# A change to a kernel

A Trainium2 kernel in raw Bass. Each change is traced through the code before it is run; then its result is given, and at the end why.

## The inputs

From the reference program:

~~~python
D_MODEL = 1024
BATCH = 1
SEQ = 1024
DEPTH = 1
CHUNK = 64
PLE_DIM = 256
EPS = 1e-6
A_HEADS = 4
A_DK = 128
A_DV = 128
A_WIDTH = A_HEADS * A_DV
B_HEADS = 8
B_HD = 64
B_WIDTH = B_HEADS * B_HD
B_LEFT_CHUNKS = 8
B_BAND = (B_LEFT_CHUNKS + 1) * CHUNK
MAX_REL = 128
N_REL = 2 * MAX_REL + 1
D_FF = ((8 * D_MODEL // 3 + 255) // 256) * 256
IN_SIZES = (A_HEADS * A_DK, A_HEADS * A_DK, A_WIDTH, A_WIDTH,
            B_WIDTH, B_WIDTH, B_WIDTH,
            D_MODEL, D_MODEL)
D_IN = sum(IN_SIZES)
DEPTH_2 = 2
N_A = max(1, DEPTH_2 // 2)
N_B = DEPTH_2 - N_A
D_RNN = 1280
RNN_BLOCKS = 10
RNN_BW = D_RNN // RNN_BLOCKS
CONV_WIDTH = 4
LRU_C = 8.0
N_HEADS = 8
QK_NOPE = 128
QK_ROPE = 64
V_DIM = 128
KV_RANK = 256
Q_RANK = 384
ROPE_THETA = 10000.0
Q_BLOCK = 128
ATTN_SCALE = (QK_NOPE + QK_ROPE) ** -0.5
_drawn_inputs = setup_inputs
def setup_inputs(seed=0):
    out = dict(first_inputs(seed))
    for name, value in second_inputs(seed + 1).items():
        if name != "x":
            out[name + "_2"] = value
    return out
def setup_inputs(seed=0):
    import zlib
    import numpy as np
    out = dict(_drawn_inputs(seed))
    spreads = {}
    factors = {'norm_mix_g': 6.799,
     'hgrn_onorm_g': 8.0,
     'attn_qnorm_g': 8.0,
     'attn_knorm_g': 8.0,
     'attn_rel_bias': 6.69,
     'norm_ffn_g': 6.873,
     'norm_ple_g': 8.0,
     'norm_a_2': 6.205,
     'b_rg_2': 8.0,
     'b_ig_2': 8.0,
     'norm_kv_2': 8.0,
     'kv_norm_2': 8.0,
     'norm_b_2': 8.0,
     'q_norm_2': 8.0,
     'final_norm_2': 2.838}
    for name, (base, spread) in spreads.items():
        noise = np.random.default_rng([zlib.crc32(name.encode()), seed]).standard_normal(out[name].shape)
        drawn = base * np.exp(spread * noise) if base else spread * noise
        out[name] = __import__('jax').numpy.asarray(drawn.astype(out[name].dtype))
    for name, factor in factors.items():
        out[name] = (out[name] * factor).astype(out[name].dtype)
    return out
~~~

## The kernel

This version passes the check below. Parts that the changes do not touch are left out, as marked.

~~~python
import numpy as np
from contextlib import ExitStack
import concourse.bass as bass
from concourse import mybir
F32 = mybir.dt.float32
F32R = mybir.dt.float32r
ACT = mybir.ActivationFunctionType
ALU = mybir.AluOpType
AX = mybir.AxisListType
P = 128
D = 1024
S = 1024
HALF = 512
EPS = 1e-6
DC = D // P
# ... lines 16 to 23 left out
SCALE_C = float((128 + 64) ** -0.5)
NEG = -1e30
LEVELS = (64, 32, 16, 8, 4, 2, 1)
NT = S // P
# ... lines 28 to 41 left out
STAGE = {}
# ... lines 43 to 53 left out
K_UNIT = STAGE["uqr0"][0]
# ... lines 55 to 109 left out
def half_of(h):
    return slice(h * HALF, (h + 1) * HALF)
# ... lines 112 to 127 left out
def await_at_least(eng, semaphore, count):
    if not isinstance(count, int) or count > 0:
        eng.wait_ge(semaphore, count)
def fused_kernel(nc, a):
    ctx = ExitStack()
    with ctx:
        def sem(name):
            return ctx.enter_context(nc.semaphore(name))
        BASE = (nc.sbuf_base + 31) // 32 * 32
        REG = 32768
        def at(name, shape, off, dt=F32):
            return nc.alloc_sbuf_tensor_at(name, shape, dt, offset=BASE + off)
        def R(r, kib=0):
            return r * REG + kib * 1024
# ... lines 142 to 164 left out
        ps = ctx.enter_context(nc.psum_tensor("ps", [P, 8, HALF], F32))
# ... lines 166 to 201 left out
        blocks = {p: [at(f"h_ffn_{name}_{part}", [P, 4, HALF], R(r, k + 8 * i), F32R) for i, part in enumerate(("high", "low"))]
                  for p, name, r, k in ((1, "first_early", 0, 0), (2, "second_early", 0, 16), (5, "first_change", 1, 0), (3, "second_late", 1, 16),
                                        (6, "corner", 3, 0), (7, "late_change", 3, 16), (4, "corner_less_early", 4, 0))}
        raw_blocks = {p: at(f"h_ffn_{name}_raw", [P, 4, HALF], R(r, k + 8)) for p, name, r, k in
                      ((5, "first_change", 1, 0), (6, "corner", 3, 8), (7, "late_change", 3, 16), (4, "corner_less_early", 4, 0))}
        late_staged = at("w_staged_late", [P, 2, 1024], R(4, 16))
        slot_late = [at(f"w_{n}_late", [P, HALF], R(4, k), F32R) for n, k in (("high", 24), ("low", 26))]
        sums = at("weight_sums", [P, 2, HALF], R(4, 28))
        first_sums, corner_terms_sb = at("weight_sums_first", [P, 2, HALF], MISC + 16384), at("corner_terms", [P, 2, HALF], R(4, 28))
        gate_sq, first_copy, up_late = sq[:, 0], sq[:, 1, 0:HALF], sq[:, 1, HALF:S]
# ... lines 212 to 223 left out
        conv = at("rnn_conv", [P, S], MISC + 4096)
        convH, convL = at("rnn_conv_high", [P, S], MISC + 8192, F32R), at("rnn_conv_low", [P, S], R(4, 16), F32R)
        r_buf = at("rnn_r", [P, S], MISC + 12288)
        i_buf = at("rnn_i", [P, S], MISC + 16384)
        w_ri = at("rnn_gate_weights", [P, RB, 2 * P], R(4, 20))
        w_riH, w_riL = [at(f"rnn_gate_weights_{n}", [P, 2 * P], R(4, k), F32R) for n, k in (("high", 30), ("low", 31))]
# ... lines 230 to 236 left out
        k_rope = at("k_rope", [P, S], R(1, 24))
        rotate = at("rope_rotate", [P, P], R(1, 28))
        causal = at("causal_mask", [P, P], R(1, 28) + 512)
        causal_r = at("causal_mask_r", [P, P], R(1, 30), F32R)
        cos_sin = at("cos_sin", [P, 2, S], R(4, 24))
        latent_squares = at("latent_squares", [P, S], R(4, 28))
        cgate = full("mla_gate", 0)
        k_nopeH, k_nopeL = full("k_nope_high", 2, F32R, 0, 2), full("k_nope_low", 2, F32R, 8, 2)
        q_nopeH, q_nopeL = full("q_nope_high", 2, F32R, 16, 2), full("q_nope_low", 2, F32R, 24, 2)
        q_ropeS = full("q_rope_split", 3, F32R, 0, 2)
        v_mla = [at(f"v_mla{k}", [P, NT, 2 * P], R(*place)) for k, place in enumerate(((3, 8), (4, 16)))]
# ... lines 248 to 253 stand in the diff
        x5 = full("x_last", 3)
        out_sb = full("x_out", 4)
        s_load = [sem(f"unit_loaded{j}") for j in range(2)]
        s_value_load = sem("value_columns_loaded")
        s_split = sem("unit_split")
        s_mm = sem("tile_done")
        s_free = [sem(f"bank{b}_read") for b in range(4)]
# ... lines 261 to 272 left out
        s_bsq, s_bsum, s_bln, s_brstd, s_bn = [sem(f"head_norm_{n}") for n in ("square", "sum", "ln", "rstd", "done")]
# ... lines 274 to 295 left out
        s_c2, s_cs, s_crstd, s_cw, s_cwh, s_cwl = [sem(f"latent_{n}") for n in ("square", "sum", "rstd", "chain", "high", "low")]
        s_rot, s_kr, s_cg = sem("k_rotated"), sem("k_rope_chain"), sem("mla_gate_silu")
        s_rotq, s_rqe, s_qready = [sem(f"q_rope_{n}") for n in ("rotated", "chain", "ready")]
        s_pread, s_normed = sem("mla_projection_read"), sem("mla_probs_normed")
        s_krH, s_krL, s_qrH, s_qrL = [sem(f"{n}_rope_{part}") for n in "kq" for part in ("high", "low")]
        s_qnH = sem("nope_high")
        s_y7h, s_y7l = sem("mla_y_high"), sem("mla_y_low")
        class Continued:
            def __init__(self, semaphore, start):
                self.semaphore, self.start = semaphore, start
            def at(self, count):
                return self.semaphore, self.start + count
        weight_sum, weight_low = Continued(s_lD, 28), Continued(s_kb, 4)
        weight_high, copied = Continued(s_lE, 28), Continued(s_hOe, 16)
        product_done, result_read, result_scaled = Continued(s_hO, 16), Continued(s_lP, 36), Continued(s_lQ, 28)
# ... lines 311 to 316 stand in the diff
        block = ctx.enter_context(nc.Block())
        def base(stage):
            u0, t0, n, T, C = STAGE[stage]
            return u0, t0, n * T, MM_PER_UNIT // (2 * T)
        def mm_count(stage, item, h):
# ... lines 322 to 357 left out
        def _(sp):
# ... lines 359 to 399 left out
            def load_pair(n):
                if n == 1:
                    sp.wait_ge(s_mm, MM_PER_UNIT * FF_UNIT)
# ... lines 403 to 409 left out
            def store_act(m):
                sp.wait_ge(s_act, 2 * m + 2)
                sp.dma_start(act_scratch(m), tmp[:]).then_inc(act_stored.semaphore, 16)
# ... lines 413 to 435 left out
            for u in range(u0 + 2, u0 + 24):
                load_unit(u)
                if u == u0 + 9:
                    sp.wait_ge(s_mm, MM_PER_UNIT * (u0 + 8))
# ... lines 440 to 451 left out
        def _(pool):
            def split(i, j, loads_elsewhere=0):
                u = 2 * i + j
                pool.wait_ge(s_load[j], (i + (1 - loads_elsewhere)) * 16)
                if not (isinstance(i, int) and i == 0):
                    pool.wait_ge(s_mm, (u - 1) * MM_PER_UNIT)
# ... lines 458 to 503 left out
            def weight_summed(out, first, second, operation, done):
                if done:
                    pool.wait_ge(*weight_sum.at(done))
                nc.gpsimd.tensor_tensor(out, first, second, operation).then_inc(weight_sum.semaphore, 1)
            def weight_lowered(n, p):
                k = product_index(n, p)
                pool.wait_ge(*weight_high.at(k + 1))
                H, L = weight_slot(k)
                nc.gpsimd.tensor_tensor(L, weight_source(n, p), f32(H), ALU.subtract).then_inc(weight_low.semaphore, 1)
# ... lines 513 to 529 left out
            pool.wait_ge(s_mm, MM_PER_UNIT * (FF_UNIT - 1))
# ... lines 531 to 535 left out
            pool.wait_ge(s_mm, MM_PER_UNIT * FF_UNIT)
# ... lines 537 to 569 left out
            for u in range(K_UNIT, K_UNIT + 12):
                if (u - K_UNIT) % 3 == 2:
                    pool.wait_ge(s_value_load, 16 * ((u - K_UNIT) // 3 + 1))
                if u > K_UNIT and (u - K_UNIT) % 3 == 0:
                    pool.wait_ge(s_mm, MM_PER_UNIT * (u - 3) + MLA_COUNT[13])
                split_late(u // 2, u % 2)
            pool.wait_ge(s_mm, MM_PER_UNIT * (K_UNIT + 9) + MLA_COUNT[13])
            items_of(pool, LOADS, split_late, K_UNIT + 12)
        class Attention:
            def __init__(self, name, items, width, scale, probs, probsT):
                self.items, self.width, self.scale, self.probs, self.probsT = items, width, scale, probs, probsT
                (self.scored, self.negated, self.probed, self.transposed, self.copied, self.summed,
                 self.inverted, self.outL) = [
# ... lines 583 to 595 left out
            return near + far + ([j - 4] if nk == 5 else [])
        band = Attention("band", [(c, j, min(j + 1, 5)) for j in reversed(range(NT)) for c in range(4)], HD_B, 1.0, probs_b, probsT_b)
        s_sums, s_invT, s_inverse = sem("band_block_inverted"), sem("band_inverse_transposed"), sem("band_inverse_copied")
        mla = Attention("mla", [(h, j, j + 1) for h in range(8) for j in reversed(range(NT))], P, SCALE_C, probs_c, probsT_c)
        def mla_scores_of(n):
# ... lines 601 to 607 stand in the diff
        def _(pe):
            def tile(stage, i, j, slot, width, column, chunks, rhs, first_wait=None, between=None, low_chunk=None):
                u0, t0, _, inc = base(stage)
                def bank_read(h):
                    await_at_least(pe, s_free[bank_of(stage, j, h)], use_of(stage, i, j))
                def chunk(h, n, c, r, low_r=None):
                    low_r = r if low_r is None else low_r
                    bank, tok = bank_of(stage, j, h), half_of(h)
# ... lines 616 to 618 left out
                    nc.tensor.matmul(ps[:, bank], wH, rhs[0][:, r, tok], start=(n == 0), stop=False)
                    nc.tensor.matmul(ps[:, bank], wH, rhs[1][:, low_r, tok], start=False, stop=False)
                    last = nc.tensor.matmul(ps[:, bank], wL, rhs[0][:, r, tok], start=False, stop=last_chunk)
                    if last_chunk:
                        last.then_inc(s_mm, inc)
# ... lines 624 to 659 left out
            def projected(stage, t, h, first=0, last=DC):
                bank, tok, slot = projection_bank(stage, t, h), half_of(h), (STAGE[stage][0] + t) % 2
                if first == 0:
                    if h == 0:
                        pe.wait_ge(s_split, STAGE[stage][0] + t + 1)
                    if bank < 4:
                        await_at_least(pe, s_free[bank], use_of(stage, 0, t))
# ... lines 667 to 675 left out
                if last == DC:
                    done.then_inc(s_mm, 8)
# ... lines 678 to 694 left out
            for g in range(2):
# ... lines 696 to 718 left out
                for m in range(LEVEL_STEPS):
                    pe.wait_ge(s_lQ, LEVEL_STEPS * g + m + 1)
                    bank, size = level_bank(m), LEVELS[m // 2]
# ... lines 722 to 801 left out
            pe.wait_ge(s_bn, DC)
            def band_scores(p):
# ... lines 804 to 816 left out
                last.then_inc(band.scored, 1)
# ... lines 818 to 826 left out
            def band_values(p):
                c, j, nk = band.items[p]
                pe.wait_ge(band.copied, 2 * p + 2)
                await_at_least(pe, band.outL, p // 4)
# ... lines 831 to 872 left out
            def product(n, p):
                k = product_index(n, p)
                bank = product_bank(n, p)
# ... lines 876 to 892 left out
                if p == 4:
                    before_last.then_inc(s_mm, 2 * MM_PER_UNIT)
                last.then_inc(product_done.semaphore, 1)
# ... lines 896 to 921 left out
            def rnn_gates(n):
# ... lines 923 to 925 left out
                for g in range(2):
                    wH, wL = [w[:, g * P:(g + 1) * P] for w in (w_riH, w_riL)]
                    for h in range(2):
                        bank, tok = 4 + 2 * g + h, half_of(h)
                        nc.tensor.matmul(ps[:, bank], wH, convH[:, tok], start=True, stop=False)
                        nc.tensor.matmul(ps[:, bank], wH, convL[:, tok], start=False, stop=False)
                        nc.tensor.matmul(ps[:, bank], wL, convH[:, tok], start=False, stop=True).then_inc(s_ri, 1)
# ... lines 933 to 952 left out
            def latent(k):
                def hook():
                    pe.wait_ge(*latent_added.at(1 + 2 * k))
                    await_at_least(pe, s_crstd, 2 * k)
# ... lines 957 to 960 left out
            gemm("cgate", (h6H, h6L), None, latent(1))
            pe.wait_ge(s_cconst, 48)
            pe.wait_ge(s_ldone, 4)
            for h in range(2):
                nc.tensor.matmul(ps[:, 6 + h], rotate[:], tmp[:, half_of(h)], start=True, stop=True).then_inc(s_rot, 1)
            def mla_matmuls(m, i_tile, pitch, chunks, column, high_low, h):
                bank, slot = mla_bank(m), i_tile % 2
                H, L = high_low
                for c in range(chunks):
                    wH = w_high[:, slot, c * pitch + column:c * pitch + column + P]
                    wL = w_low[:, slot, c * pitch + column:c * pitch + column + P]
                    nc.tensor.matmul(ps[:, bank], wH, H[:, c, half_of(h)], start=(c == 0), stop=False)
                    nc.tensor.matmul(ps[:, bank], wH, L[:, c, half_of(h)], start=False, stop=False)
                    last = nc.tensor.matmul(ps[:, bank], wL, H[:, c, half_of(h)], start=False, stop=(c == chunks - 1))
                return last
            def mla_projection(m):
                p, i = m // 16, m % 16
                u0, bank = K_UNIT + 3 * p, mla_bank(m)
# ... lines 979 to 986 stand in the diff
                    pe.wait_ge(s_split, u0 + 1)
                    mla_matmuls(m, u0, P, 3, 0, (cqH, cqL), i).then_inc(s_mm, 8)
                elif i in (2, 4, 12, 13):
                    t, h = (0, i // 2 - 1) if i < 12 else (1, i - 12)
                    pe.wait_ge(s_split, u0 + 2)
                    mla_matmuls(m, u0 + 1, 2 * P, 3, t * P, (cqH, cqL), h).then_inc(s_mm, 4)
# ... lines 993 to 999 stand in the diff
                    mla_matmuls(m, u0 + 2, HALF, 2, t * P, (ckvH, ckvL), h).then_inc(s_mm, 2)
                else:
                    slot = (u0 + 2) % 2
                    for k in range(2):
                        tok = slice((2 * (i - 8) + k) * P, (2 * (i - 8) + k + 1) * P)
                        out = ps[:, bank, k * 2 * P:(k + 1) * 2 * P]
# ... lines 1006 to 1011 left out
                    last.then_inc(s_mm, 2)
            def mla_scores(n):
                H, j, nk = mla.items[n]
                e = H % 2
                if n % 8 < 2:
                    pe.wait_ge(s_pread, 12 if H == 0 else 16 * (H // 2) + (16 if e else 8))
                    pe.wait_ge(s_qrL, H + 1)
                    pe.wait_ge(s_krL, 1)
                await_at_least(pe, mla.probed, n - 1)
                queries = slice(j * P, (j + 1) * P)
                for b in range((nk + 3) // 4):
                    k0, k1 = b * HALF, min((b + 1) * HALF, nk * P)
                    bank = 2 * (n % 2) + b
                    out = ps[:, bank, 0:k1 - k0]
# ... lines 1026 to 1031 left out
                    if diagonal:
                        last = nc.tensor.matmul(ps[:, bank, k1 - k0 - P:k1 - k0], ident_r[:], causal_r[:], start=False, stop=True)
                last.then_inc(mla.scored, 1)
            def mla_transposed(n):
                nk = mla.items[n][2]
                pe.wait_ge(s_normed, n + 1)
                await_at_least(pe, mla.copied, n)
                for k in range(nk):
                    last = nc.tensor.transpose(transposed_flat[:, k * P:(k + 1) * P], mla.probs[:, n % 2, k * P:(k + 1) * P], ident[:])
                last.then_inc(mla.transposed, 1)
            def mla_values(n):
                H, _, nk = mla.items[n]
                if n % 16 == 0:
                    pe.wait_ge(s_pread, 16 * (n // 16) + 12)
                pe.wait_ge(mla.copied, n + 1)
                await_at_least(pe, mla.outL, n)
                for k in range(nk):
                    last = nc.tensor.matmul(ps[:, 6, 0:P], v_mla[H // 2 % 2][:, k, (H % 2) * P:(H % 2 + 1) * P],
                                            mla.probsT[:, n % 2, k * P:(k + 1) * P], start=(k == 0), stop=(k == nk - 1))
                last.then_inc(mla.summed, 1)
# ... lines 1052 to 1054 left out
            pe.wait_ge(s_kr, 2)
            mla_scores(0)
            mla_scores(1)
            for n in range(64):
                fillers = mla_fillers(n)
                mla_transposed(n)
                if len(fillers) == 2:
                    mla_projection(fillers[0])
                if n + 2 < 64:
                    mla_scores(n + 2)
# ... lines 1065 to 1071 stand in the diff
            gemm("wob", (y7H, y7L), lambda r: (s_y7l, r + 1), between_last=lambda: last_sum(0))
            last_sum(1)
        @block.scalar
        def _(act):
            def split_x(q, x, H, gain, ready=None, squares=True, late=0, n=DC):
                def chunk(i, j):
# ... lines 1078 to 1083 left out
                    if H is not None:
                        last = nc.scalar.activation(chunk_of(H, m), chunk_of(x, m), ACT.Copy, scale=vec[:, bass.ds(m + gain, 1)])
# ... lines 1086 to 1106 left out
            for m in range(DC):
                act.wait_ge((s_x if m % 2 else s_xe)[m // 2], 16)
                nc.scalar.activation(h1H[:, m], x1[:, m], ACT.Copy, scale=V(G_MIX + m)).then_inc(s_h, 1)
# ... lines 1110 to 1118 left out
            nc.scalar.activation(ident_r[:], ident[:], ACT.Copy).then_inc(s_ldone, 1)
# ... lines 1120 to 1162 left out
            for g in range(2):
# ... lines 1164 to 1166 left out
                for b in range(4):
                    act.wait_ge(s_iT, 4 * g + b + 1)
                    nc.scalar.activation(zi[:, b * 2 * CG:(b + 1) * 2 * CG], ps[:, 4 + b], ACT.Copy).then_inc(s_iTe, 1)
# ... lines 1170 to 1180 left out
                for b in range(4):
                    act.wait_ge(s_hT, 4 * g + b + 1)
                    nc.scalar.activation(k_end[:, b * 2 * CG:(b + 1) * 2 * CG], ps[:, 4 + b], ACT.Copy).then_inc(s_hTe, 1)
                if g == 0:
                    gate_silu(1)
                for c in range(NT):
                    part = slice(c * CG, (c + 1) * CG)
                    act.wait_ge(s_hO, NT * g + c + 1)
                    nc.scalar.activation(o_h[:, part], ps[:, 5, 0:CG], ACT.Copy, scale=float(P ** -0.5)).then_inc(s_hOe, 1)
# ... lines 1190 to 1195 left out
            def head_squares(c):
# ... lines 1197 to 1200 left out
                nc.scalar.activation(squares_high[:], tmp[:], ACT.Copy).then_inc(s_bsq, 1)
            def head_rstd(c):
                act.wait_ge(s_bsum, 2 * c + 2)
                await_at_least(act, s_bn, c)
                for h in range(2):
                    nc.scalar.activation(acc[:, half_of(h)], ps[:, 4 + h], ACT.Ln, bias=eps, scale=1.0 / HD_B).then_inc(s_bln, 1)
                for h in range(2):
                    act.wait_ge(s_bln, 2 * c + h + 1)
# ... lines 1209 to 1211 left out
            for c in range(DC):
                head_squares(c)
                head_rstd(c)
                if c < 4:
                    for t in (2 * c, 2 * c + 1):
                        act.wait_ge(s_vT, t + 1)
                        nc.scalar.activation(v_tok[:, t], ps[:, 6 + t % 2], ACT.Copy).then_inc(s_vt, 1)
            for h in range(2):
                act.wait_ge(s_gst[h], 16 * GATE_FIRST["gates1"])
            def inverse_copied(blocks_done):
                act.wait_ge(s_invT, blocks_done)
                await_at_least(act, band.outL, blocks_done - 1)
                nc.scalar.activation(inverse_sums[:].rearrange("p c t -> p (c t)"), ps[:, 4], ACT.Copy).then_inc(s_inverse, 1)
# ... lines 1225 to 1234 left out
            for m in range(4):
                nc.scalar.activation(oaH[:, m], oa[m // GH][:, m % GH], ACT.Copy).then_inc(s_oh, 1)
# ... lines 1237 to 1243 left out
            act.wait_ge(band.outL, NT)
            for m in range(4):
                nc.scalar.activation(obH[:, m], ob[:, m], ACT.Copy).then_inc(s_oh, 1)
# ... lines 1247 to 1249 left out
            act.wait_ge(s_mm, MM_PER_UNIT * STAGE["merge"][0])
# ... lines 1251 to 1256 left out
            def merged_high(i, j):
                m = 2 * i + j
                act.wait_ge(s_mg, m + 1)
                nc.scalar.activation(chunk_of(mgH, m), gate_in[:, j, 0], ACT.Copy).then_inc(s_mgh, 1)
# ... lines 1261 to 1269 left out
            def weight_heightened(n, p):
                k = product_index(n, p)
                if k < 4:
                    act.wait_ge(s_mm, MM_PER_UNIT * (FF_UNIT - 1 + k // 2))
                elif k == 4:
                    act.wait_ge(s_mm, MM_PER_UNIT * FF_UNIT)
# ... lines 1276 to 1281 left out
                nc.scalar.activation(weight_slot(k)[0], weight_source(n, p), ACT.Copy).then_inc(weight_high.semaphore, 1)
            def block_heightened(p, c, scale=1.0):
                H = blocks[p][0]
                act.wait_ge(*block_raw.at({5: c + 1, 6: 4 + 2 * c + 2, 7: 12 + 2 * c + 2, 4: 12 + 2 * c + 1}[p]))
                nc.scalar.activation(H[:, c], raw_blocks[p][:, c], ACT.Copy, scale=scale).then_inc(block_high.semaphore, 1)
            def first_copied(n):
                act.wait_ge(*(result_read.at(5 * n) if n else (s_l, 2 * DC)))
                act.wait_ge(*product_done.at(product_index(n, 1) + 1))
                nc.scalar.activation(first_copy, ps[:, product_bank(n, 1)], ACT.Copy).then_inc(copied.semaphore, 1)
            def up_copied(n):
# ... lines 1292 to 1294 left out
                nc.scalar.activation(up_late, ps[:, product_bank(n, 5)], ACT.Copy).then_inc(copied.semaphore, 1)
# ... lines 1296 to 1298 left out
            def corner_term_of(c, times):
# ... lines 1300 to 1302 left out
                nc.scalar.activation(corner_terms_sb[:, c % 2], x2[:, 4 + c, half_of(1)], ACT.Copy, scale=gain(4 + c)).then_inc(corner_term.semaphore, 1)
            for m in range(DC):
# ... lines 1305 to 1312 left out
                else:
                    nc.scalar.activation(blocks[3][0][:, m % 4], x2[:, m, half_of(1)], ACT.Copy, scale=gain(m)).then_inc(s_h, 1)
# ... lines 1315 to 1322 left out
            nc.scalar.activation(sq[:, 1], x2[:, DC - 1], ACT.Square).then_inc(corner_term.semaphore, 1)
# ... lines 1324 to 1377 left out
            def act_high(m):
                g, r = ff_group(m)
                act.wait_ge(*act_loaded(m))
                nc.scalar.activation(act_groups[g][0][:, r], act_raw[g][:, r], ACT.Copy).then_inc(s_acth, 1)
# ... lines 1382 to 1387 left out
            act.wait_ge(s_mm, mm_count("dn1", 7, 1))
            act.dma_start(p_in[:], a["pT"]).then_inc(s_x2, 16)
            act.wait_ge(s_x2, 32)
            for c in range(2):
                nc.scalar.activation(pH[:, c], p_in[:, c], ACT.Copy).then_inc(s_ph, 1)
            split_x(2, x2, h2H, G_PLE, updated("dn2"))
            norm_rstd(2)
            def ple(i, j):
# ... lines 1396 to 1401 left out
                nc.scalar.activation(chunk_of(h4H, m), chunk_of(x2, m), ACT.Copy, scale=vec[:, bass.ds(m + G_A, 1)]).then_inc(s_h, 1)
# ... lines 1403 to 1408 left out
            def y_high(n):
                act.wait_ge(s_yg, n + 1)
                nc.scalar.activation(chunk_of(yH, n), chunk_of(rgate, n), ACT.Copy).then_inc(s_yh, 1)
# ... lines 1412 to 1423 left out
            def x_reloaded():
                act.wait_ge(s_mm, mm_count("xg", 2 * RB - 1, 1))
                for k in range(4):
                    act.dma_start(x4[:, 2 * k:2 * k + 2], a["x_spill_rnn"][:, 2 * k:2 * k + 2]).then_inc(s_x[k], 16)
            def rnn_block(n):
# ... lines 1429 to 1431 left out
                nc.scalar.activation(w_riH[:], w_ri[:, n] if static else w_ri[:, bass.ds(n, 1)], ACT.Copy).then_inc(s_wrh, 1)
                act.wait_ge(s_cv, 4 * n + 4)
                nc.scalar.activation(convH[:], conv[:], ACT.Copy).then_inc(s_ch, 1)
# ... lines 1435 to 1450 left out
            for k, (stage, chunks, width, src, H) in enumerate((("dkv", 2, 256, ckv, ckvH), ("cq", 3, 384, cq, cqH))):
                if k == 0:
                    act.wait_ge(s_free[bank_of(stage, 2, 1)], use_of(stage, 0, 2) + 1)
                    act.dma_start(rotate[:], a["rotate"]).then_inc(s_cconst, 16)
# ... lines 1455 to 1464 left out
                inverse_root([(acc[:, half_of(h)], ps[:, 4 + h], 1.0 / width, s_crstd) for h in range(2)])
                for c in range(chunks):
                    act.wait_ge(s_cw, 2 * k + c + 1)
                    nc.scalar.activation(H[:, c], src[:, c], ACT.Copy).then_inc(s_cwh, 1)
# ... lines 1469 to 1474 stand in the diff
                nc.scalar.activation(chunk_of(cgate, 2 * i + j), chunk_of(cgate, 2 * i + j), ACT.Silu).then_inc(s_cg, 1)
            items_of(act, DC, mla_gate)
            act.wait_ge(s_kr, 4)
            nc.scalar.activation(k_ropeH[:, 0], k_rope[:], ACT.Copy).then_inc(s_krH, 1)
# ... lines 1479 to 1484 stand in the diff
                    h, dst = (i - 6 if i < 12 else i - 14), k_nopeH
                else:
                    return
                act.wait_ge(s_mm, mla_done(m))
                await_at_least(act, mla.scored, 8 * (2 * p + t - 1))
                nc.scalar.activation(dst[:, t, half_of(h)], ps[:, mla_bank(m)], ACT.Copy).then_inc(s_qnH, 1)
            def mla_rope_high(H):
                rows = slice(64 * (H % 2), 64 * (H % 2) + 64)
                act.wait_ge(s_qready, 2 * (H // 2) + 2)
                await_at_least(act, mla.scored, 8 * (H - 1))
                nc.scalar.activation(q_ropeS[rows, H % 2], q_rope[rows], ACT.Copy).then_inc(s_qrH, 1)
            def mla_exp(n):
                q, nk = n % 4, mla.items[n][2]
                act.wait_ge(mla.negated, n + 1)
                await_at_least(act, mla.transposed, n - 1)
                nc.scalar.activation(mla.probs[:, n % 2, 0:nk * P], mla_scores_of(n), ACT.Exp,
                                     bias=stat[:, 4 + q:5 + q], accum_out=stat[:, 8 + q:9 + q]).then_inc(mla.probed, 1)
            def mla_normed(n):
                q, nk = n % 4, mla.items[n][2]
                act.wait_ge(mla.inverted, n + 1)
                nc.scalar.activation(mla.probs[:, n % 2, 0:nk * P], mla.probs[:, n % 2, 0:nk * P], ACT.Copy,
# ... lines 1506 to 1513 left out
            for n in range(64):
# ... lines 1515 to 1521 left out
                    mla_high(fillers[0])
                if n + 2 < 64:
                    mla_exp(n + 2)
                if fillers:
# ... lines 1526 to 1535 stand in the diff
                act.wait_ge(s_free[bank_of("wob", 1, h)], use_of("wob", 3, 1) + 1)
                nc.scalar.activation(sq[:, 1, half_of(h)], x5[:, DC - 1, half_of(h)], ACT.Square).then_inc(s_fsq, 1)
                nc.scalar.activation(derived[0:1, 73:74], eps[0:1], ACT.Ln)
                act.wait_ge(s_nsum, 2 * 5 + h + 1)
                inverse_root([(rstd[:, half_of(h)], ps[:, 4 + h], 1.0 / D, s_rstd)])
        @block.vector
        def _(dve):
            def low_of(L, source, H):
                return nc.vector.tensor_tensor(L, source, f32(H), ALU.subtract)
# ... lines 1545 to 1563 left out
            def read(stage, i, j, h, operation):
                dve.wait_ge(s_mm, mm_count(stage, 2 * i + j, h))
                bank = bank_of(stage, j, h)
                operation(ps[:, bank]).then_inc(s_free[bank], 1)
# ... lines 1568 to 1589 left out
            def projection_read(stage, t, h, operation):
                dve.wait_ge(s_mm, mm_count(stage, t, h))
# ... lines 1592 to 1754 left out
            def head_normed(c):
                dve.wait_ge(s_brstd, 2 * c + 2)
                nc.vector.scalar_tensor_tensor(out=qk_b[:, c], in0=qk_b[:, c], scalar=qk_gains[:, c:c + 1],
                                               in1=acc[:], op0=ALU.mult, op1=ALU.mult).then_inc(s_bn, 1)
# ... lines 1759 to 1766 left out
            def squares_low_of(c):
                dve.wait_ge(s_bsq, 2 * c + 2)
                low_of(squares_low[:], tmp[:], squares_high[:]).then_inc(squares_lowered.semaphore, 1)
# ... lines 1770 to 1862 left out
            def block_lowered(p, c, scale=1.0):
                H, L = blocks[p]
# ... lines 1865 to 1908 left out
            def result(n, p, out, other):
                dve.wait_ge(*product_done.at(product_index(n, p) + 1))
                nc.vector.tensor_tensor(out, ps[:, product_bank(n, p)], other, ALU.add).then_inc(result_read.semaphore, 1)
                dve.wait_ge(*result_read.at(5 * n + {2: 1, 3: 2, 6: 3, 7: 4, 4: 5}[p]))
            def summed(out, first, second):
                nc.vector.tensor_tensor(out, first, second, ALU.add).then_inc(result_sum.semaphore, 1)
            def rescaled(x, h):
                return nc.vector.tensor_tensor(x, x, rstd[:, half_of(h)], ALU.mult)
            def ff_pair(n):
# ... lines 1918 to 1922 left out
                rescaled(gate_early, 0).then_inc(result_scaled.semaphore, 1)
# ... lines 1924 to 1928 left out
                rescaled(gate_late, 1).then_inc(result_scaled.semaphore, 1)
# ... lines 1930 to 1932 left out
                rescaled(up_late, 1).then_inc(result_scaled.semaphore, 1)
# ... lines 1934 to 1938 left out
            def ff_pair_early(n):
                gate_early = gate_sq[:, half_of(0)]
                result(n, 4, up_early, first_copy)
                rescaled(up_early, 0).then_inc(result_sum.semaphore, 1)
                dve.wait_ge(*result_sum.at(3 * n + 3))
                nc.vector.tensor_tensor(tmp[:, half_of(0)], gate_early, up_early, ALU.mult).then_inc(s_act, 1)
            def act_low(m):
                g, r = ff_group(m)
                H, L = act_groups[g]
                dve.wait_ge(s_acth, m + 1)
                low_of(L[:, r], act_raw[g][:, r], H[:, r]).then_inc(s_actl, 1)
            def first_pair():
# ... lines 1951 to 1963 left out
                rescaled(gate_early, 0).then_inc(result_scaled.semaphore, 1)
                dve.wait_ge(*result_sum.at(2))
                rescaled(gate_late, 1).then_inc(result_scaled.semaphore, 1)
                rescaled(up_late, 1).then_inc(result_scaled.semaphore, 1)
                rescaled(up_early, 0).then_inc(result_sum.semaphore, 1)
# ... lines 1969 to 1974 left out
            def last_pair(n):
# ... lines 1976 to 1979 left out
                rescaled(gate_early, 0).then_inc(result_scaled.semaphore, 1)
# ... lines 1981 to 1987 left out
                rescaled(gate_late, 1).then_inc(result_scaled.semaphore, 1)
# ... lines 1989 to 1996 left out
                rescaled(up_late, 1).then_inc(result_scaled.semaphore, 1)
                rescaled(up_early, 0).then_inc(result_sum.semaphore, 1)
# ... lines 1999 to 2014 left out
            for c in range(2):
                dve.wait_ge(s_ph, c + 1)
                low_of(pL[:, c], p_in[:, c], pH[:, c]).then_inc(s_pl, 1)
            split_x(2, x2, h2H, h2L, G_PLE, add_to("dn2", x2))
            for t in range(DC):
                if t == 6:
                    dve.wait_ge(s_mm, mm_count("proj", 7, 1))
# ... lines 2022 to 2053 left out
            def y_low(n):
                dve.wait_ge(s_yh, n + 1)
                low_of(chunk_of(yL, n), chunk_of(rgate, n), chunk_of(yH, n)).then_inc(s_yl, 1)
# ... lines 2057 to 2059 left out
            def rnn_block(n):
# ... lines 2061 to 2075 left out
                low_of(w_riL[:], w_ri[:, n] if first else w_ri[:, bass.ds(n, 1)], w_riH[:]).then_inc(s_wrl, 1)
                dve.wait_ge(s_ch, n + 1)
                low_of(convL[:], conv[:], convH[:]).then_inc(s_cl, 1)
# ... lines 2079 to 2127 left out
            for k, (stage, chunks, src, H, L, gains) in enumerate((("dkv", 2, ckv, ckvH, ckvL, V(V_KVN, 2)), ("cq", 3, cq, cqH, cqL, latent_gains))):
# ... lines 2129 to 2134 left out
                for c in range(1, chunks):
# ... lines 2136 to 2138 left out
                    nc.vector.tensor_tensor(acc[:], acc[:], latent_squares[:], ALU.add).then_inc(latent_added.semaphore, 1)
                dve.wait_ge(s_crstd, 2 * k + 2)
# ... lines 2141 to 2143 left out
                for c in range(chunks):
                    dve.wait_ge(s_cwh, 2 * k + c + 1)
                    low_of(L[:, c], src[:, c], H[:, c]).then_inc(s_cwl, 1)
            dve.wait_ge(s_xs5, 16)
            scaled("cgate", cgate)
            for h in range(2):
                dve.wait_ge(s_rot, h + 1)
                nc.vector.tensor_tensor(sq[:, 0, half_of(h)], ps[:, 6 + h], cos_sin[:, 1, half_of(h)], ALU.mult).then_inc(s_kr, 1)
            nc.vector.tensor_tensor(k_rope[:], tmp[:], cos_sin[:, 0], ALU.mult).then_inc(s_kr, 1)
            dve.wait_ge(s_kr, 3)
            nc.vector.tensor_tensor(k_rope[:], k_rope[:], sq[:, 0], ALU.add).then_inc(s_kr, 1)
            dve.wait_ge(s_krH, 1)
            low_of(k_ropeL[:, 0], k_rope[:], k_ropeH[:, 0]).then_inc(s_krL, 1)
            def mla_read(m):
                p, i = m // 16, m % 16
# ... lines 2159 to 2165 stand in the diff
                    dve.wait_ge(s_rotq, 2 * p + h + 1)
                    nc.vector.tensor_tensor(turned, bank, cos_sin[:, 1, half_of(h)], ALU.mult).then_inc(s_pread, 1)
                    nc.vector.tensor_tensor(x, x, cos_sin[:, 0, half_of(h)], ALU.mult).then_inc(s_rqe, 1)
                    dve.wait_ge(s_rqe, 2 * p + h + 1)
                    dve.wait_ge(s_pread, m + 1)
                    nc.vector.tensor_tensor(x, x, turned, ALU.add).then_inc(s_qready, 1)
                elif i in (2, 4, 12, 13, 6, 7, 14, 15):
                    h = {2: 0, 4: 1, 12: 0, 13: 1, 6: 0, 7: 1, 14: 0, 15: 1}[i]
                    H, L = (q_nopeH, q_nopeL) if i in (2, 4, 12, 13) else (k_nopeH, k_nopeL)
                    dve.wait_ge(s_qnH, 8 * p + {2: 1, 4: 2, 6: 3, 7: 4, 12: 5, 13: 6, 14: 7, 15: 8}[i])
                    low_of(L[:, t, half_of(h)], bank, H[:, t, half_of(h)]).then_inc(s_pread, 1)
                else:
                    r = 2 * (i - 8)
                    dve.wait_ge(s_mm, mla_done(m))
                    await_at_least(dve, mla.summed, 16 * (p - 1))
                    nc.vector.tensor_copy(v_mla[p % 2][:, r:r + 2].rearrange("p r n -> p (r n)"), bank).then_inc(s_pread, 1)
            def mla_rope_low(H):
# ... lines 2183 to 2185 left out
                low_of(q_ropeS[other, e], q_rope[rows], q_ropeS[rows, e]).then_inc(s_qrL, 1)
            def mla_max(n):
                q = n % 4
                dve.wait_ge(mla.scored, n + 1)
                nc.vector.reduce_max(stat[:, 4 + q:5 + q], mla_scores_of(n), AX.X, negate=True).then_inc(mla.negated, 1)
            def mla_inverse(n):
                q = n % 4
                dve.wait_ge(mla.probed, n + 1)
                nc.vector.reciprocal(stat[:, 12 + q:13 + q], stat[:, 8 + q:9 + q]).then_inc(mla.inverted, 1)
            def mla_probs_copied(m):
                nk = mla.items[m][2]
# ... lines 2197 to 2202 stand in the diff
                y = cgate[:, H, j * P:(j + 1) * P]
                nc.vector.tensor_tensor(y, ps[:, 6, 0:P], y, ALU.mult).then_inc(mla.outL, 1)
            for m in range(12):
                if m == 6:
                    mla_rope_low(0)
# ... lines 2208 to 2212 left out
            for n in range(64):
# ... lines 2214 to 2219 left out
                mla_probs_copied(n)
                if len(fillers) == 2:
                    mla_read(fillers[0])
                if n + 2 < 64:
# ... lines 2224 to 2235 stand in the diff
            for h in range(2):
                xm = x5[:, DC - 1, half_of(h)]
                read("wob", 3, 1, h, lambda p: nc.vector.tensor_tensor(xm, p, xm, ALU.add))
                dve.wait_ge(s_fsq, h + 1)
# ... lines 2240 to 2291 left out
def _constants():
# ... lines 2293 to 2295 left out
    rotate = np.zeros((P, P), np.float32)
# ... lines 2297 to 2341 left out
~~~

## The check

Each version is built for the chip and then run in the instruction-level simulator with its race detector on. The run must end, and the outputs must be finite and agree with the reference within bounds. A version can fail by a data race, a semaphore race, a deadlock, NaN or inf, wrong values, a read of memory that it has not written, or a refusal by the build. The simulator fills memory that was never written with NaN and refuses most reads of bytes that still belong to an earlier tile.

## Change 1, to the kernel above

~~~diff
--- before.py
+++ after.py
@@ -248,6 +248,8 @@
         rotated = at("q_rope_rotated", [P, S], R(3, 28))
         k_ropeH, k_ropeL = full("k_rope_high", 3, F32R, 16, 1), full("k_rope_low", 3, F32R, 20, 1)
         q_rope = at("q_rope", [P, S], R(3, 24))
+        rope_high, rope_low = at("q_rope_high", [P, S], R(1, 24), F32R), at("q_rope_low", [P, S], R(3, 28), F32R)
+        rotate_r = at("rope_rotate_r", [P, P], R(1, 28), F32R)
         probs_c = at("probs_mla", [P, 2, S], MISC + 4096)
         probsT_c = at("probs_mla_T", [P, 2, S], MISC + 12288)
         y7H, y7L = full("y_mla_high", 2, F32R), full("y_mla_low", 1, F32R)
@@ -311,6 +313,7 @@
         result_sum = Continued(s_hw, 8)
         act_stored, pair_loaded = Continued(s_hm, 16), [s_load, s_gin]
         block_raw, block_high, block_low, corner_term = Continued(s_hst, 14), Continued(s_h2, 16), Continued(s_hout, 8), Continued(s_iTe, 8)
+        rope_highed, rope_copied = Continued(s_bln, 16), Continued(s_bn, 8)
         squares_lowered, latent_added = Continued(s_ha, 12), Continued(s_hscan, 2)
         s_out, s_fin = sem("out_stored"), sem("out_ready")
         s_fsq, s_fsum = sem("last_squares"), sem("last_square_sum")
@@ -601,7 +604,7 @@
             b = 2 * (n % 2)
             return ps[:, b:b + 2].rearrange("p b n -> p (b n)")[:, 0:mla.items[n][2] * P]
         def mla_bank(m):
-            return m % 4 if m < 12 else 7
+            return m % 8 if m < 12 else 7
         def mla_done(m):
             return MM_PER_UNIT * (K_UNIT + 3 * (m // 16)) + MLA_COUNT[m % 16]
         @block.tensor
@@ -979,8 +982,12 @@
                 if m < 4:
                     t = 6 + m // 2
                     pe.wait_ge(s_free[m], use_of("cgate", 0, 6 + (bank_of("cgate", 0, 0) // 2 + m // 2) % 2) + 1)
+                elif m < 6:
+                    pe.wait_ge(s_crstd, 4)
+                elif m < 8:
+                    pe.wait_ge(s_kr, 2)
                 elif m < 12:
-                    pe.wait_ge(s_pread, m - 3)
+                    pe.wait_ge(s_pread, m - 7)
                 else:
                     pe.wait_ge(s_pread, m)
                 if i in (0, 1):
@@ -993,7 +1000,8 @@
                 elif i in (3, 5):
                     h = i // 2 - 1
                     pe.wait_ge(s_pread, 16 * p + h + 1)
-                    nc.tensor.matmul(ps[:, bank], rotate[:], q_rope[:, half_of(h)], start=True, stop=True).then_inc(s_rotq, 1)
+                    nc.tensor.matmul(ps[:, bank], rotate_r[:], rope_high[:, half_of(h)], start=True, stop=False)
+                    nc.tensor.matmul(ps[:, bank], rotate_r[:], rope_low[:, half_of(h)], start=False, stop=True).then_inc(s_rotq, 1)
                 elif i in (6, 7, 14, 15):
                     t, h = (0, i - 6) if i < 12 else (1, i - 14)
                     pe.wait_ge(s_split, u0 + 3)
@@ -1065,7 +1073,6 @@
                 if fillers:
                     mla_projection(fillers[-1])
                 mla_values(n)
-            pe.wait_ge(mla.outL, 64)
             def last_sum(h):
                 pe.wait_ge(s_fsum, h + 1)
                 nc.tensor.matmul(ps[:, 4 + h], ones[:], acc[:, half_of(h)], start=True, stop=True).then_inc(s_nsum, 1)
@@ -1469,6 +1476,7 @@
             act.wait_ge(s_cwl, 5)
             act.wait_ge(s_cconst, 32)
             act.dma_start(cos_sin[:], a["cos_sin"]).then_inc(s_cconst, 16)
+            nc.scalar.activation(rotate_r[:], rotate[:], ACT.Copy)
             nc.scalar.activation(causal_r[:], causal[:], ACT.Copy).then_inc(s_ldone, 1)
             def mla_gate(i, j):
                 act.wait_ge(s_free[bank_of("cgate", j, 1)], use_of("cgate", i, j) + 1)
@@ -1479,6 +1487,12 @@
             def mla_high(m):
                 p, i = m // 16, m % 16
                 t = i // 12
+                if i in (0, 1):
+                    act.wait_ge(s_mm, mla_done(m))
+                    act.wait_ge(s_krL, 1)
+                    await_at_least(act, s_rotq, 2 * p)
+                    nc.scalar.activation(rope_high[:, half_of(i)], ps[:, mla_bank(m)], ACT.Copy).then_inc(rope_highed.semaphore, 1)
+                    return
                 if i in (2, 4, 12, 13):
                     h, dst = (i // 2 - 1 if i < 12 else i - 12), q_nopeH
                 elif i in (6, 7, 14, 15):
@@ -1526,10 +1540,13 @@
                     mla_high(fillers[-1])
                 if n + 2 < 64:
                     mla_normed(n + 2)
+            act.wait_ge(mla.scored, 64)
+            act.wait_ge(mla.outL, 56)
+            for m in range(DC - 1):
+                nc.scalar.activation(y7H[:, m], cgate[:, m], ACT.Copy).then_inc(s_y7h, 1)
             act.wait_ge(mla.outL, 64)
             act.dma_start(x5[:], a["x_spill_mla"]).then_inc(s_xld5, 16)
-            for m in range(DC):
-                nc.scalar.activation(y7H[:, m], cgate[:, m], ACT.Copy).then_inc(s_y7h, 1)
+            nc.scalar.activation(y7H[:, DC - 1], cgate[:, DC - 1], ACT.Copy).then_inc(s_y7h, 1)
             split_x(6, x5, None, 0, updated("wob"), late=4, n=DC - 1)
             act.wait_ge(s_l, 52 + 6)
             for h in range(2):
@@ -2159,7 +2176,11 @@
                 t, bank = i // 12, ps[:, mla_bank(m)]
                 if i in (0, 1):
                     dve.wait_ge(s_mm, mla_done(m))
-                    nc.vector.tensor_copy(q_rope[:, half_of(i)], bank).then_inc(s_pread, 1)
+                    nc.vector.tensor_copy(q_rope[:, half_of(i)], bank).then_inc(rope_copied.semaphore, 1)
+                    dve.wait_ge(*rope_copied.at(2 * p + i + 1))
+                    dve.wait_ge(*rope_highed.at(2 * p + i + 1))
+                    await_at_least(dve, s_qready, 2 * p)
+                    low_of(rope_low[:, half_of(i)], q_rope[:, half_of(i)], rope_high[:, half_of(i)]).then_inc(s_pread, 1)
                 elif i in (3, 5):
                     h = i // 2 - 1
                     x, turned = q_rope[:, half_of(h)], rotated[:, half_of(h)]
@@ -2197,6 +2218,9 @@
                 dve.wait_ge(mla.transposed, m + 1)
                 await_at_least(dve, mla.summed, m - 1)
                 nc.vector.tensor_copy(mla.probsT[:, m % 2, 0:nk * P], transposed_flat[:, 0:nk * P]).then_inc(mla.copied, 1)
+            def y_low_of(m):
+                dve.wait_ge(s_y7h, m + 1)
+                low_of(y7L[:, m], cgate[:, m], y7H[:, m]).then_inc(s_y7l, 1)
             def mla_gated(m):
                 H, j, _ = mla.items[m]
                 dve.wait_ge(mla.summed, m + 1)
@@ -2224,12 +2248,14 @@
                     mla_max(n + 2)
                 if fillers:
                     mla_read(fillers[-1])
+                if n == 63:
+                    y_low_of(0)
+                    y_low_of(1)
                 mla_gated(n)
                 if n + 2 < 64:
                     mla_inverse(n + 2)
-            for m in range(DC):
-                dve.wait_ge(s_y7h, m + 1)
-                low_of(y7L[:, m], cgate[:, m], y7H[:, m]).then_inc(s_y7l, 1)
+            for m in range(2, DC):
+                y_low_of(m)
             dve.wait_ge(s_xld5, 16)
             split_x(6, x5, None, None, 0, add_to("wob", x5), late=4, n=DC - 1)
             dve.wait_ge(s_l, 52 + 7)
~~~

### Trace

1. The hunks in order.
- New names: `rope_high` (F32R) at R(1,24), `rope_low` (F32R) at R(3,28), `rotate_r` (F32R) at R(1,28).
- New counters: `rope_highed` on `s_bln` from 16, `rope_copied` on `s_bn` from 8.
- `mla_bank(m)` becomes `m % 8` for m < 12.
- TensorE bank waits: `s_crstd` 4 for m = 4, 5; `s_kr` 2 for m = 6, 7; `s_pread` m − 7 for m = 8..11.
- The rotation becomes two matmuls on `rotate_r`, `rope_high`, `rope_low`.
- `pe.wait_ge(mla.outL, 64)` before "wob" is removed.
- ScalarE copies `rotate` to `rotate_r`.
- ScalarE `mla_high` gains a branch for i = 0, 1 reading `ps[:, mla_bank(m)]`.
- ScalarE writes `y7H[:, 0..6]` after `mla.outL` 56 and `y7H[:, 7]` after 64.
- VectorE `mla_read` for i = 0, 1: copy, then `low_of(rope_low...)`.
- `y_low_of`: calls 0 and 1 move inside trip n = 63.

2. Counter starts. `head_rstd` increments `s_bln` twice per c for DC = 8, which gives 16. `head_normed` increments `s_bn` once per c, and `pe.wait_ge(s_bn, DC)` agrees with 8. Both starts match.

3. Aliases. `rope_high` shares R(1,24) with `k_rope`. The last reader of `k_rope` is the `low_of(k_ropeL...)` that increments `s_krL`, and the new branch has `act.wait_ge(s_krL, 1)`. The ScalarE read for `k_ropeH` precedes it through `s_krH`. Later overwrites wait for `s_rotq` 2p, the previous pair's matmuls. Those matmuls wait on `s_pread`, which the `low_of` read of `rope_high` increments. This alias is closed.

4. `rope_low` shares R(3,28) with `rotated`. For half h, `low_of` writes it and increments `s_pread` to 16p + h + 1. The matmul waits for that count. `turned` overwrites the half only after `s_rotq` 2p + h + 1. The next pair's write waits for `s_qready` 2p, after the add that reads `turned`. Each handover has a wait.

5. `rotate_r` occupies the same bytes as `rotate`, R(1,28), 512 bytes per partition, ending where `causal` begins. The copy is in place and carries no increment. The next instruction, the `causal_r` copy, increments `s_ldone`, and the Trainium skill, "PSUM — Partial Sum Buffer", gives the ScalarE queue as strict FIFO. TensorE reads `rotate[:]` for the k rotation after `pe.wait_ge(s_ldone, 4)`. Whether 4 is this copy's increment depends on lines that are left out. TensorE then reads, as F32, bytes last written under `rotate_r`. The copy follows `act.wait_ge(s_cconst, 32)`, a count that two DMAs can share; which DMAs those are is not printed. This stays open and small.

6. Banks in the prologue. m = 0..11 now land in banks 0,1,2,3,4,5,6,7,0,1,2,3. Banks 4 and 5 were last read by `inverse_root` for k = 1, with `s_crstd` reaching 2k + 2 = 4. Banks 6 and 7 were read by the two multiplies that bring `s_kr` to 2. m = 8 reuses bank 0 and waits for `s_pread` 1, the read of m = 0; m = 11 waits for 4, the read of m = 3. For m = 0 the `s_pread` increment follows `rope_copied` and `rope_highed`, so both readers of bank 0 have finished before TensorE overwrites it. `mla_scores(0)` writes banks 0 and 1 after `s_pread` 12. m = 12 writes bank 7 after `s_pread` 12, which covers m = 7. The write-after-read side holds.

7. Do the two readers of one bank overlap? Take m = 0, with p = 0, i = 0 and bank 0.
- ScalarE: `act.wait_ge(s_mm, mla_done(m))`, `act.wait_ge(s_krL, 1)`, no `s_rotq` wait since 2p = 0, then `activation(rope_high[:, half_of(i)], ps[:, mla_bank(m)], ACT.Copy)`.
- VectorE: `dve.wait_ge(s_mm, mla_done(m))`, then `tensor_copy(q_rope[:, half_of(i)], bank)`.
VectorE produces `s_krL` 1 itself, just before the `mla_read` calls, so that increment releases ScalarE when VectorE moves on to its copy. The wait on `rope_highed` stands after the `tensor_copy`, not before it. ScalarE never waits on `rope_copied`. Both reads cover all 128 partitions of the bank.

8. The same holds at m = 1 (bank 1) and at m = 16, 17, 32, 33, 48, 49 (bank 7). At m = 16 ScalarE also waits for `s_rotq` 2, which TensorE reached at m = 5; it says nothing of VectorE's copy at m = 16. The other projections are ordered: for i = 2, VectorE reads the bank only after `dve.wait_ge(s_qnH, 8 * p + 1)`, the completion of ScalarE's read. The new branch has no such chain. The Trainium skill, "PSUM — Partial Sum Buffer", states that two different engines on one bank and quadrant at once raise a collision, ScalarE read against VectorE read included, and that colliding readers mostly get wrong data. This pair is unordered on every schedule: a PSUM bank conflict. It presumes that `mla_high(0)` and `mla_high(1)` are called; the calling loop is left out. If they were not, `rope_highed` would never be met and VectorE would hang.

9. The removed `pe.wait_ge(mla.outL, 64)`. "wob" writes banks 0 to 3, guarded by `s_free` and by `s_y7l` r + 1. `s_y7l` 1 needs `s_y7h` 1, which needs `act.wait_ge(mla.scored, 64)`, and ScalarE has issued `mla_exp(63)` earlier, in trip 61. TensorE itself waited for `s_normed` 64 in `mla_transposed(63)`, so the score banks are read. The last `mla_gated` reads bank 6, outside banks 0 to 3 and outside `last_sum`'s banks 4 and 5. `bank_of` is not printed; `s_free` has four entries. No conflict is shown here.

10. Early `y7H` writes. `y7H` covers region 2, the home of `k_nope` and `q_nope`, last read by the score matmuls; `mla.scored` 64 covers them. `cgate[:, m]` for m ≤ 6 is complete at `mla.outL` 8(m + 1) ≤ 56. `cgate[:, 7]` is read after 64. `y7L[:, 0]` and `y7L[:, 1]` span R(1,0) to R(1,8), away from `rope_high` at 24 KiB. They are written after `s_y7h`.

11. Deadlock at n = 63? `y_low_of(0)` needs `s_y7h` 1, which needs `mla.outL` 56. VectorE has issued `mla_gated(62)` by then, count 63. ScalarE's first seven copies need nothing from `mla_gated(63)`. No cycle. In the prologue, `rope_highed` needs `s_krL` 1, issued earlier on VectorE, and `s_krH` 1 comes earlier on ScalarE; this resolves too.

12. Operands. `rotate_r`, `rope_high` and `rope_low` are F32R in SBUF, written by ScalarE copies or by `low_of`, whose single `f32(H)` view and two SBUF inputs start at partition 0. The group opens with `start=True` and closes with `stop=True` on one bank. No build refusal is visible.

13. Weighing. The in-place `rotate_r` copy of step 5 is met earlier but is only a possible fault, since it rests on unprinted counts. The two reads of bank 0 at m = 0 lack any ordering on every schedule and recur at seven more projections. The forecast is a PSUM bank conflict reported as a data race at the first q-rope projection. The remaining chance of a pass lies in a detector that lets two reads of one bank overlap.

Verdict before the run: it fails with a data race (chance of passing: 14 in 100).

### Result

The version read memory that it had not written, or went out of bounds.

~~~text
RuntimeError: Attempt to read data for sbuf tensor rope_rotate_177 (id: 134) accessed memory that's potentially conflicting with
  - rope_rotate_r_196 (line 139, 
~~~

## Trying a fix

Step 5 found it. `rope_rotate_177` (id 134) is `rotate` and `rope_rotate_r_196` is `rotate_r`; the k rotation likely makes the refused read. Line 139 belongs to the second name, and the message is cut there. The repair must copy after that rotation's last read.

~~~diff
--- before.py
+++ after.py
@@ -1000,4 +1000,5 @@
                 elif i in (3, 5):
                     h = i // 2 - 1
+                    pe.wait_ge(s_krH, 2)
                     pe.wait_ge(s_pread, 16 * p + h + 1)
                     nc.tensor.matmul(ps[:, bank], rotate_r[:], rope_high[:, half_of(h)], start=True, stop=False)
@@ -1477,5 +1478,4 @@
             act.wait_ge(s_cconst, 32)
             act.dma_start(cos_sin[:], a["cos_sin"]).then_inc(s_cconst, 16)
-            nc.scalar.activation(rotate_r[:], rotate[:], ACT.Copy)
             nc.scalar.activation(causal_r[:], causal[:], ACT.Copy).then_inc(s_ldone, 1)
             def mla_gate(i, j):
@@ -1485,4 +1485,5 @@
             act.wait_ge(s_kr, 4)
             nc.scalar.activation(k_ropeH[:, 0], k_rope[:], ACT.Copy).then_inc(s_krH, 1)
+            nc.scalar.activation(rotate_r[:], rotate[:], ACT.Copy).then_inc(s_krH, 1)
             def mla_high(m):
                 p, i = m // 16, m % 16
@@ -2177,7 +2178,7 @@
                 if i in (0, 1):
                     dve.wait_ge(s_mm, mla_done(m))
+                    dve.wait_ge(*rope_highed.at(2 * p + i + 1))
                     nc.vector.tensor_copy(q_rope[:, half_of(i)], bank).then_inc(rope_copied.semaphore, 1)
                     dve.wait_ge(*rope_copied.at(2 * p + i + 1))
-                    dve.wait_ge(*rope_highed.at(2 * p + i + 1))
                     await_at_least(dve, s_qready, 2 * p)
                     low_of(rope_low[:, half_of(i)], q_rope[:, half_of(i)], rope_high[:, half_of(i)]).then_inc(s_pread, 1)
~~~

`s_kr` 4 follows both k rotation matmuls, so the in-place copy comes after the last read of `rotate`; `s_krH` 2 then releases TensorE. VectorE's wait for `s_krH` 1 stays safe, because the second increment follows the first on ScalarE. Moving the `rope_highed` wait also orders the two bank readers of step 7, and ScalarE needs nothing from that copy. Left-out counts on `s_bln`, `s_bn` or `s_krH` could still hide another fault. Chance of passing: 77 in 100.

The patched version passed the check.

The pass confirms that the later copy clears the refusal, and that the in-place copy's own read of `rotate` is accepted; the patched version was not run on a chip. That leaves the k rotation as the only printed read of `rotate` that can have been refused. The patch cures the fault. Moving the copy was not the only repair: free bytes for `rotate_r`, clear of `rotate`, would also have ended the alias. The moved `rope_highed` wait orders step 7's two bank readers, but no run tested it alone. The wait for `s_krH` 2 adds little: `s_pread` already follows `rope_highed`, which ScalarE increments after the copy.

## Why change 1 failed

The check refuses most reads of bytes that still belong to an earlier tile. Here `rotate_r` had written the bytes, and the k rotation then read them under the old name `rotate`. Before the change, no other printed name wrote `rotate`'s bytes between its DMA and the k rotation. Whether the alias alone harms a chip depends on what the F32R copy does to the entries of `rotate`, which are not printed.

The trace in hindsight. Step 5 saw the cause and dropped it with "This stays open and small." It treated the alias as a question of semaphore counts and did not ask whether the check accepts an ordered read under the old name.

Step 13 then ranked wrongly: "only a possible fault, since it rests on unprinted counts". The change of owner needs no count, and it precedes the projection m = 0 on ScalarE. That the k rotation reads after it rests on `s_ldone` 4, whose count is partly left out; the refusal shows that it did. The bank conflict of steps 7 and 8 stands by the skill page, but the first run never reached it, and the patched version orders the two reads, so no run tells whether this check reports it. The verdict was right that the version fails and wrong in naming a data race. Step 5 also says that the DMAs behind `s_cconst` 32 are not printed, but one is: `act.dma_start(rotate[:], a["rotate"]).then_inc(s_cconst, 16)`.

To carry over. When a change places a new tensor name over any bytes of a live one, list every read under the old name from the first write under the new name onward. Unless the old name has written those bytes again, as `rotated` does after `rope_low`, this check refuses most reads of them that come after that write, however well semaphores order them, and such a read ranks by where it falls in the run.
